# A change to a kernel

A Trainium2 kernel in raw Bass. Each change is traced through the code before it is run; then its result is given, and at the end why.

## The inputs

From the reference program:

~~~python
D_MODEL = 1024
BATCH = 1
SEQ = 256
DEPTH = 1
N_META = 16
GDN_HEADS = 8
GDN_DK = 128
GDN_DV = 128
CONV_WIDTH = 4
CHUNK = 64
ATT_HEADS = 8
ATT_KV_HEADS = 2
ATT_HD = 128
ATT_GROUP = ATT_HEADS // ATT_KV_HEADS
IDX_HEADS = 8
IDX_HD = 64
TOPK_MAX = 256
Q_BLOCK = 128
ROPE_THETA = 10000.0
D_FF = 4 * D_MODEL
EPS = 1e-6
GDN_QK_W = GDN_HEADS * GDN_DK
GDN_V_W = GDN_HEADS * GDN_DV
ATT_Q_W = ATT_HEADS * ATT_HD
ATT_KV_W = ATT_KV_HEADS * ATT_HD
SPLITS = (GDN_QK_W, GDN_QK_W, GDN_V_W, GDN_V_W, GDN_HEADS, GDN_HEADS,
          ATT_Q_W, ATT_KV_W, ATT_KV_W, IDX_HEADS * IDX_HD, IDX_HD, IDX_HEADS,
          D_MODEL, D_MODEL)
N_IN = sum(SPLITS)
GRID_W = 64
CTX_LEN = 256
N_HEADS = 8
HEAD_DIM = D_MODEL // 16
QK_W = N_HEADS * 2 * HEAD_DIM
V_W = N_HEADS * 2 * HEAD_DIM
ATTN_SCALE = HEAD_DIM ** -0.5
ROT_FREQS = HEAD_DIM // 4
ROPE_BASE = 10000.0
LAMBDA_STD = 0.1
F_GROUPS = 4
F_GROUP_DIM = D_MODEL // 8
F_W = F_GROUPS * F_GROUP_DIM
Q_OFF = 0
K_OFF = Q_OFF + QK_W
def setup_inputs(seed=0):
    out = dict(first_inputs(seed))
    for name, value in second_inputs(seed + 1).items():
        if name != "x":
            out[name + "_2"] = value
    return out
def setup_inputs(seed=0):
    import zlib
    import numpy as np
    out = dict(_drawn_inputs(seed))
    spreads = {}
    factors = {'gdn_norm': 3.819,
     'post_mix_norm': 3.606,
     'pre_mlp_norm': 4.044,
     'post_mlp_norm': 4.626,
     'ctx_2': 3.254,
     'b_mod_2': 4.923,
     'norm1_g_2': 8.0,
     'norm2_g_2': 8.0,
     'lam_q1_2': 64.0,
     'lam_k1_2': 8.0,
     'lam_q2_2': 8.0,
     'lam_k2_2': 7.838,
     'subln_g_2': 44.262,
     'b_router_group_2': 8.0,
     'b_router_expert_2': 25.706,
     'final_g_2': 23.389}
    for name, (base, spread) in spreads.items():
        noise = np.random.default_rng([zlib.crc32(name.encode()), seed]).standard_normal(out[name].shape)
        drawn = base * np.exp(spread * noise) if base else spread * noise
        out[name] = __import__('jax').numpy.asarray(drawn.astype(out[name].dtype))
    for name, factor in factors.items():
        out[name] = (out[name] * factor).astype(out[name].dtype)
    return out
~~~

## The kernel

This version passes the check below. Parts that the changes do not touch are left out, as marked.

~~~python
import math
from contextlib import ExitStack
import concourse.bass as bass
import numpy as np
from concourse import mybir
D = 1024
KT = D // 128
META = 16
SEQ = 256
T = META + SEQ
H = 8
CH = 128
# ... lines 13 to 24 left out
N_EXP = 16
LAM_INIT = 0.8 - 0.6 * math.exp(-0.0)
EH = D // 2
NGRP = 4
PAIRS = N_EXP // 2
CAP = 64
UNIT_COLS = 256
SLOTS = 6
# ... lines 33 to 43 left out
    at, out = 0, {}
# ... lines 45 to 93 left out
    for units, before in (((("up", 0), ("up", 1)), ("mod", 11)), ((("k2", 0), ("q2", 0)), ("mod", 16)), ((("gate2a", 1),), ("mod", 18))):
# ... lines 95 to 98 left out
USED = weight_order()
ORDER = stream_order(USED) + [("av", 0)]
CONV_UNITS = 12
SPLIT_KINDS = ("gk", "gq", "gv", "gz", "aq", "ak", "iq", "gate_a", "bg", "gate_b", "bd", "wo", "up", "down", "q2", "k2", "v2", "f2", "gate2a", "ao", "gate2f", "fo", "wo2")
FILLERS = (("gz", 0), ("gz", 1))
PLAIN_UNITS = (("gk", 0),) + FILLERS
CONV_SPLIT = CONV_UNITS - 1
SPLIT_UNITS = [unit for unit in USED if unit[0] in SPLIT_KINDS and unit not in PLAIN_UNITS]
SPLIT = {unit: d for d, unit in enumerate(SPLIT_UNITS)}
# ... lines 108 to 114 left out
SINGLE_UNITS = EXPERT_UNITS // 2
assert EXPERT_SLOTS >= EXPERT_UNITS and len(EARLY) + len(MIDDLE) <= EXPERT_UNITS
STAGGER = 48
# ... lines 118 to 123 stand in the diff
        self.eng, self.sem, self.n = eng, sem, 0
    def __call__(self, ins):
        self.n += 1
# ... lines 127 to 129 left out
class Banks:
    def __init__(self, full, free):
        self.full, self.free = full, free
        self.turn, self.filled, self.freed = 0, [0] * 8, [0] * 8
        self.at, self.full_when, self.free_when = {}, {}, {}
    def take(self, name, drains, bank=None):
# ... lines 136 to 138 left out
        before = self.freed[bank]
        self.freed[bank] += drains
        self.at[name] = bank
# ... lines 142 to 144 left out
        bank = self.at[name]
# ... lines 146 to 148 left out
def build(nc, stream, h_in, ctx_in, c1_in, c2_in, sm_in, ws_in, wr_in, lam_in, out):
    f32 = mybir.dt.float32
    ALU, ACT, AX = mybir.AluOpType, mybir.ActivationFunctionType, mybir.AxisListType.X
    mul, add, sub = ALU.mult, ALU.add, ALU.subtract
    top = ExitStack()
    with top:
        def sb(stack, name, *shape):
            return stack.enter_context(nc.sbuf_tensor(name, list(shape), f32))
        def sbr(stack, name, *shape):
            return stack.enter_context(nc.sbuf_tensor(name, list(shape), mybir.dt.float32r))
        def sem(name):
            return top.enter_context(nc.semaphore(name))
        _before_ring = sb(top, "before_ring", 128, RING_LEAD)
        with ExitStack() as same:
            ring_low = sbr(same, "ring_low", 128, SLOTS, KT * UNIT_COLS)
        ring = sb(top, "ring", 128, SLOTS, KT * UNIT_COLS)
# ... lines 165 to 169 left out
        hT = sb(top, "hT", 128, KT, SEQ)
        modT = sb(top, "modT", 128, MOD_TILES, 2)
        silu_c = sb(top, "silu_c", 128, KT, QUAD + 2 * MOD_GROUP - 2)
        with ExitStack() as same:
            yb_low = sbr(same, "yb_low", 128, D)
# ... lines 175 to 179 left out
        rB = sb(top, "rB", 128, T)
        root = sb(top, "root", 128, T)
# ... lines 182 to 189 left out
        def small(name):
            a, w = SM[name]
            return sm[:, a:a + w]
        ident, upper = cst("ident"), cst("upper")
        ones, eps = sb(top, "ones", 128, 128)[:, :], sb(top, "eps", 128, 1)[:, :]
        dense = ExitStack()
        with ExitStack() as same:
# ... lines 197 to 203 stand in the diff
            with ExitStack() as same:
                nT_low = sbr(same, "nT_low", 128, KT, PITCH)[:, :, 0:T]
            nT = sb(mixer, "nT", 128, KT, PITCH)[:, :, 0:T]
            nT_high = sbr(mixer, "nT_high", 128, KT, PITCH)[:, :, 0:T]
            _behind_nT = sb(mixer, "behind_nT", 128, 16)
            with ExitStack() as same:
                nT_rest = sbr(same, "nT_rest", 128, KT, T)
            with ExitStack() as same:
                low = sb(same, "low", 128, NSYS, 128)
            with ExitStack() as same:
                y_gdn_low = sbr(same, "y_gdn_low", 128, H, SEQ)
# ... lines 215 to 235 left out
            with ExitStack() as m:
# ... lines 237 to 240 left out
                _before_merged_high = sb(m, "before_merged_high", 128, 4 * HALF_LINE)
                with ExitStack() as same:
                    merged_high = sbr(same, "merged_high", 128, KT, SEQ)
                y_gdn_high = sbr(m, "y_gdn_high", 128, H, SEQ)
# ... lines 245 to 253 left out
                lmask = sb(m, "lmask", 128, 2, T)
                prob = sb(m, "prob", 128, 2, T)
# ... lines 256 to 262 stand in the diff
                ak = sb(m, "ak", 128, KV_HEADS, T)
                y_dsa_high = sbr(m, "y_dsa_high", 128, H, SEQ)
        with ExitStack() as m:
# ... lines 266 to 270 left out
            up = sbr(m, "up", 128, FT, 2, SEQ)
# ... lines 272 to 274 left out
            nMs = sbr(m, "nMs", 128, KT, 2, SEQ)
# ... lines 276 to 278 left out
        with ExitStack() as m:
# ... lines 280 to 290 left out
            v2 = sb(m, "v2", 128, 4, D)
# ... lines 292 to 312 left out
        with ExitStack() as m:
# ... lines 314 to 316 left out
            mix2 = h2tok[:, :, :].rearrange("p a (b n) -> p (a b) n", n=SEQ)
# ... lines 318 to 322 left out
            pick = sbr(m, "pick", 128, 2, 4 * CAP)
            pick_again = sb(m, "pick_again", 128, 2, 2 * CAP)
            spread = sbr(m, "spread", 128, SEQ)
# ... lines 326 to 328 left out
            with ExitStack() as same:
                yb_high = sbr(same, "yb_high", 128, D)
            yb = sb(m, "yb", 128, D)
            sg = sb(m, "sg", 128, EH)
            hid_rows = sb(m, "hid_rows", 128, EH)
            hid = sb(m, "hid", 128, 4, 2 * CAP)
            unit_step = sb(m, "unit_step", 128, N_EXP)
# ... lines 336 to 342 stand in the diff
        h2 = c1[:, h2_at:h2_at + KT * SEQ].rearrange("p (k n) -> p k n", n=SEQ)
        sq2 = h2
        h2tok_high = c1_rounded[:, h2_at:h2_at + 2 * D].rearrange("p (q n) -> p q n", q=2)
# ... lines 346 to 350 left out
        banks = Banks([sem(f"bank_full{b}") for b in range(8)], [sem(f"bank_free{b}") for b in range(8)])
# ... lines 352 to 362 left out
        act_step, dve_step, out_stored = sem("act_step"), sem("dve_step"), sem("out_stored")
        block = top.enter_context(nc.Block())
        def ring_unit(g):
# ... lines 366 to 371 stand in the diff
            s, n = split_place(d)
            eng.wait_ge(unit_used[s], n)
        def unit_done(kind, u):
# ... lines 375 to 403 left out
        def full(eng, name):
            eng.wait_ge(*banks.full_when[name])
# ... lines 406 to 408 left out
        def emptied(eng, name, but=0):
            eng.wait_ge(banks.free[banks.at[name]], banks.free_when[name] - but)
# ... lines 411 to 416 left out
        gained_ready = sem("gained_ready")
# ... lines 418 to 422 left out
        yb_high_ready = sem("yb_high_ready")
# ... lines 424 to 427 left out
        normed_ready = sem("normed_ready")
# ... lines 429 to 464 left out
        pick_ready = sem("pick_ready")
        moe_step = sem("moe_step")
        high_ready = sem("high_ready")
        low_ready = sem("low_ready")
# ... lines 469 to 485 left out
        ys_ready = sem("ys_ready")
        scattered = sem("scattered")
        out_ready = sem("out_ready")
# ... lines 489 to 547 left out
        def _(pe):
# ... lines 549 to 558 left out
            def take(name, drains=1, bank=None):
                b, before = banks.take(name, drains, bank)
                if before:
                    pe.wait_ge(banks.free[b], before)
                return psum[b]
            def done(name, ins):
                ins.then_inc(banks.fill(name), 1)
# ... lines 566 to 569 left out
            def tiles_of_unit(kind, u, rhs, n, names, k_ready):
                s, cnt = unit(kind, u)
# ... lines 572 to 579 left out
                last.then_inc(unit_used[s], 1)
                banks.full_when[names[-1]] = (unit_used[s], cnt)
            def split_unit(kind, u, cols=UNIT_COLS):
# ... lines 583 to 589 stand in the diff
                s, cnt, d, (high_w, low_w) = split_unit(kind, u)
                dst = [take(name, drains) for name in names]
                into = [dst[j % len(names)][:, 0:n] if len(names) == 2 else dst[0][:, j * n:(j + 1) * n] for j in range(2)]
                for k in range(KT):
                    k_ready(k)
                    among(k)
                    for j in range(2):
                        w = high_w[:, k, j * 128:(j + 1) * 128]
                        first = k == 0 and (j == 0 or len(names) == 2)
                        nc.tensor.matmul(into[j], w, high_x(k), start=first, stop=False, skip_group_check=True)
                        nc.tensor.matmul(into[j], w, low_x(k), start=False, stop=False, skip_group_check=True)
                halfway()
                low_parts(d)
                for j in range(2):
                    for k in range(KT):
                        last = nc.tensor.matmul(into[j], low_w[:, k, j * 128:(j + 1) * 128], high_x(k), start=False, stop=(k == KT - 1), skip_group_check=True)
# ... lines 606 to 609 left out
            def mod_unit(u):
                s, cnt = unit("mod", u)
# ... lines 612 to 655 left out
            for t in range(0, 24, 2):
# ... lines 657 to 659 left out
                if t == 0:
                    tiles_of_unit(kind, u, gained, T, names, k_ready=lambda k: pe.wait_ge(gained_ready, k + 1))
# ... lines 662 to 982 left out
            def keys_of_stream():
                s, cnt, high_w, low_w, dst = keys_begun[0]
# ... lines 985 to 1209 left out
            pe.wait_ge(routed_ready, 2)
            dst = take("rank")
            nc.tensor.matmul(dst[:, 0:32], cst2("earlier"), rt[:, 20:22, 0:N_EXP], start=True, stop=False, skip_group_check=True)
# ... lines 1213 to 1220 stand in the diff
                for j in range(2):
                    pe.wait_ge(*expert_loaded(n, i + j, again))
                    w.append(expert_weights(n, i + j).rearrange("p (k n) -> p k n", n=cols))
# ... lines 1224 to 1230 left out
            def gather_blocks(fts, width, at=0):
                per = 512 // width
                for ft in fts:
                    b, c = (ft - at) // per, (ft - at) % per
                    dst = psum[b][:, c * width:(c + 1) * width]
                    for qt in range(2):
                        for part in (h2tok_high, h2tok_low):
                            last = nc.tensor.matmul(dst, part[:, qt, ft * 128:(ft + 1) * 128], pick[:, qt, 0:width],
                                                    start=(qt == 0 and part is h2tok_high), stop=(qt == 1 and part is h2tok_low))
# ... lines 1240 to 1246 stand in the diff
                            last = nc.tensor.matmul(psum[i][:, (ft % 4) * 2 * CAP:(ft % 4 + 1) * 2 * CAP], h2tok[:, qt, ft * 128:(ft + 1) * 128],
                                                    pick_first[:, qt, :], start=(qt == 0 and ft % 4 == 0), stop=(qt == 1 and ft % 4 == 3), skip_group_check=True)
                    last.then_inc(gathered, 1)
            def scatter(count, signal=False, first=False, fts=range(KT)):
                if fts[0] == 0:
                    pe.wait_ge(spread_ready, count + 1)
                for ft in fts:
                    if ft % 4 == 0:
                        pe.wait_ge(ys_ready, count * 2 + 1 + ft // 4)
                    for part in (yb_high, yb_low):
                        last = nc.tensor.matmul(acc[ft // 2][:, (ft % 2) * SEQ:(ft % 2 + 1) * SEQ], part[:, ft * 128:(ft + 1) * 128], spread[:, :],
                                                start=first and ft % 2 == 0 and part is yb_high, stop=False, skip_group_check=True)
                    if signal and ft % 2:
                        last.then_inc(scattered, 1)
            def rows_of_one(again, q):
                pe.wait_ge(*expert_loaded(PAIRS, 4 + q, again))
# ... lines 1263 to 1267 left out
                last.then_inc(expert_used(PAIRS, 4 + q)[0], 1)
            def expert_pass(n, again, count, gates, first=False):
                def rows_ready(k):
                    if k % 4 == 0:
                        pe.wait_ge(xs_ready, rows_taken(again) - 1 + k // 4 if n == PAIRS else k // 4 + 1)
# ... lines 1273 to 1308 left out
                elif n == PAIRS - 2:
# ... lines 1310 to 1312 left out
                for q in range(2):
# ... lines 1314 to 1317 left out
                        gather_blocks(range(4, KT), 4 * CAP, at=4)
                    if n < PAIRS:
                        half_rows(n, again, 8 + 2 * q, psum[2 + q], hid, 4, 512)
# ... lines 1321 to 1333 stand in the diff
                last = nc.tensor.matmul(psum[0][:, 0:SEQ], ones, sq2[:, k, :], start=(k == 0), stop=(k == KT - 1))
            done("ss_out", last)
        @block.sync
        def _(sp):
            for i in range(4):
                sp.dma_start(qc[:, 2 * i:2 * i + 2, :], h_in[:, 2 * i:2 * i + 2, :]).then_inc(h_loaded[i], 16)
            sp.dma_start(sm[:, :], sm_in).then_inc(sm_loaded, 16)
            for s in range(SLOTS):
                sp.dma_start(ring[:, s, :], stream[s]).then_inc(unit_loaded[s], 16)
                if s == 3:
                    sp.dma_start(c1[:, :], c1_in).then_inc(c1_loaded, 16)
            with sp.Fori(1, BASE) as i:
                for s in range(SLOTS):
                    sp.wait_ge(unit_used[s], i)
                    sp.dma_start(ring[:, s, :], stream[i * SLOTS + s]).then_inc(unit_loaded[s], 16)
            for s in range(REST):
                sp.wait_ge(unit_used[s], BASE)
                sp.dma_start(ring[:, s, :], stream[BASE * SLOTS + s]).then_inc(unit_loaded[s], 16)
            for g in range(len(AHEAD), PAIRS * EXPERT_UNITS):
                n, i = divmod(g, EXPERT_UNITS)
                slot, turn = expert_place(n, i)
                if slot - SLOTS in LATE and turn == 0:
                    sp.wait_ge(*unit_done("wo2", 3))
                else:
                    sem_used, used = expert_used(n, i)
                    sp.wait_ge(sem_used, used - 1)
                sp.dma_start(expert_weights(n, i), stream[FIRST_EXPERT + g]).then_inc(expert_loaded(n, i)[0], 16)
            extra = extra_passes(sp)
            with sp.Fori(0, extra) as x:
                first = sp.value_load(plan[0:1, bass.ds(x + MAX_EXTRA, 1)], min_val=0, max_val=(PAIRS - 1) * EXPERT_UNITS + 1)
                for i in range(SINGLE_UNITS):
                    sem_used, turn = expert_used(PAIRS, i, x)
# ... lines 1366 to 1372 stand in the diff
        def _(pool):
            pool.dma_start(wr[:, :, :], wr_in).then_inc(small_loaded, 16)
            pool.dma_start(lam[0:64, 0:4], lam_in).then_inc(small_loaded, 16)
            pool.wait_ge(nT_ready, KT)
            pool.dma_start(beside[:, :, 0:UNIT_COLS], stream[ORDER.index(("av", 0))].rearrange("p (k n) -> p k n", n=UNIT_COLS)).then_inc(beside_loaded, 16)
            for at, n, name in ((UNIT_COLS, 16, "gba"), (UNIT_COLS + 16, 8, "iw")):
# ... lines 1379 to 1387 left out
            for n, (l, g) in enumerate(LEVEL_ITEMS[:-4]):
                if n == 2:
                    for h in range(H):
                        pool.wait_ge(decay_exp_ready, h + 1)
                        pool.wait_ge(*banks.full_when[("KQ", h)])
                        nc.gpsimd.tensor_copy(egl[:, 2 * h:2 * h + 2], scr[:, h % 2, 256:512].rearrange("p (a b) -> p a b", b=128)[:, :, 127])
                        nc.gpsimd.tensor_tensor(qc[:, h, META:T], qc[:, h, META:T], scr[:, h % 2, 256:512], mul).then_inc(gpsimd_product, 1)
                    pool.wait_ge(*banks.full_when[("GB", H - 1)])
                    nc.gpsimd.memset(inv[:, :, :], 0.0).then_inc(cleared_ready, 1)
                    emptied(pool, ("GB", H - 1))
                if n >= 2:
                    pool.wait_ge(*banks.full_when[("P", n - 2)])
# ... lines 1400 to 1407 left out
            pool.dma_start(hT[:, :, :], h_in[:, :, META:T]).then_inc(res_loaded, 16)
# ... lines 1409 to 1435 left out
        def _(act):
            step = Steps(act, act_step)
            A = nc.scalar.activation
            def evac(name, dst, width, scale=1.0):
# ... lines 1440 to 1442 left out
                A(dst, src, ACT.Copy, scale=scale).then_inc(free(name), 1)
            def evac_mod(u):
                if u == MOD_GROUPS[MOD_AT[u]][1] - 1:
                    evac(("mod_row", u), mod_rows[:, MOD_AT[u] % MOD_SLOTS, :], UNIT_COLS)
# ... lines 1447 to 1449 left out
            def highs(end):
                for d in range(highs_done[0], end):
                    s, n = split_place(d)
# ... lines 1453 to 1459 stand in the diff
            def rms_root(name, n, dst, width=D):
                A(dst, full(act, name)[:, 0:n], ACT.Sqrt, bias=eps, scale=1.0 / width).then_inc(free(name), 1)
            act.wait_ge(ones_ready, 1)
# ... lines 1463 to 1466 left out
            rms_root("ss_in", T, root[:, :])
            act.wait_ge(sm_loaded, 16)
            A(a1[:, :, :], small("c").rearrange("p (k n) -> p k n", n=2), ACT.Sigmoid).then_inc(sig_ready, 1)
            highs(1)
            for k in range(KT):
                act.wait_ge(nT_ready, k + 1)
                A(nT_high[:, k, :], nT[:, k, :], ACT.Copy).then_inc(nT_high_ready, 1)
            highs(2)
            def l2_square(i):
# ... lines 1476 to 1478 left out
                if i >= 2:
                    act.wait_ge(*banks.full_when[("l2", i - 2)])
                A(dst if i < H else dst.rearrange("p (a b) -> p a b", b=SEQ), src, ACT.Square).then_inc(sq_ready, 1)
            def tap(t):
                kind, j = CONV_TILES[t]
                if t < 2:
                    act.wait_ge(gained_ready, KT + t + 1)
                A(conv_dst(t), full(act, (kind, j))[:, 0:T], ACT.Copy, scale=sm[:, tap_at(t, 0):tap_at(t, 0) + 1]).then_inc(tap_ready, 1)
# ... lines 1487 to 1491 left out
            def l2_roots():
# ... lines 1493 to 1497 left out
                for j in range(4):
                    A(sums[:, 2 * j * T:2 * (j + 1) * T], sums[:, 2 * j * T:2 * (j + 1) * T], ACT.Exp, scale=-0.5).then_inc(l2_ready, 1)
                for j in range(4):
                    A(l2_sums_of(H + j), l2_sums_of(H + j), ACT.Exp, scale=-0.5).then_inc(l2_ready, 1)
# ... lines 1502 to 1529 left out
            for g in range(3):
# ... lines 1531 to 1536 left out
                A(av[0:rows, (g + 1) % 3, :], bank[0:rows, 0:UNIT_COLS], ACT.Copy).then_inc(free(("avgba", g)), 1)
# ... lines 1538 to 1543 left out
            def product_out(n):
                if n >= 2:
                    act.wait_ge(*banks.full_when[("QT", n - 2)])
                    if LEVEL_ITEMS[n - 2][0] == 0:
                        emptied(act, ("QT", n - 2))
                if LEVEL_ITEMS[n][0] == LEVELS - 1:
                    A(prod[64:128, n % 2, 0:256], full(act, ("P", n))[64:128, 0:256], ACT.Copy).then_inc(free(("P", n)), 1)
# ... lines 1551 to 1597 left out
            for ci in range(NCH):
                for hg in range(2):
                    evac(("vn", ci, hg), scr[:, hg, 512:1024], 512)
                if ci == 0:
                    act.wait_ge(*banks.full_when[("QT", len(LEVEL_ITEMS) - 1)])
# ... lines 1603 to 1616 left out
            for j in range(4):
                A(attn[:, 4 * j:4 * j + 4, :], attn[:, 4 * j:4 * j + 4, :], ACT.Exp, scale=-0.5).then_inc(free(("yss", j)), 1)
# ... lines 1619 to 1633 left out
            def second_gate(u):
# ... lines 1635 to 1638 left out
                A(gate[:, u % 2, :], full(act, ("gate_b", u))[:, :], ACT.Copy if u == 0 else ACT.Sigmoid).then_inc(free(("gate_b", u)), 1)
# ... lines 1640 to 1650 left out
            for n in range(len(ATT) + 4):
                if n < len(ATT):
# ... lines 1653 to 1656 left out
                    if n >= 2:
                        act.wait_ge(*banks.full_when[("pt", n - 2)])
                    A(prob[:, n % 2, 0:nkeys(qt)], lmask[:, n % 2, 0:nkeys(qt)], ACT.Exp, bias=stat[:, n % 2, 0:1],
                      accum_out=stat[:, n % 2, 1:2]).then_inc(pexp_ready, 1)
                if 2 <= n < len(ATT) + 2:
# ... lines 1662 to 1664 left out
                    if k >= 2:
                        act.wait_ge(*banks.full_when[("ao", k - 2)])
                    nt = len(key_tiles(qt))
                    A(probT[:, k % 2, 0:nt * 128], bank[:, 0:nt * 128], ACT.Copy).then_inc(free(("pt", k)), 1)
                if n >= 4:
                    qt, h = ATT[n - 4]
                    A(y_dsa_high[:, h, qt * 128:(qt + 1) * 128], full(act, ("ao", n - 4))[:, 0:128], ACT.Copy).then_inc(y_dsa_high_ready, 1)
# ... lines 1672 to 1682 left out
            def square_and_scale(name, i, gains, sq=sq, mix=mix):
                bank = full(act, name)
                A(sq[:, 2 * i:2 * i + 2, :], bank[:, :].rearrange("p (a b) -> p a b", b=SEQ), ACT.Square).then_inc(mix_sq, 1)
                for j in range(2):
# ... lines 1687 to 1692 stand in the diff
                    A(dst[:, k, :], hT[:, k, :], ACT.Square).then_inc(h_sq, 1)
            for u in range(4):
                square_and_scale(("wo", u), u, small("g_post_mix"), sq_first, mix_first)
# ... lines 1696 to 1700 left out
            rms_root("ss_mix", SEQ, root[:, 0:SEQ])
# ... lines 1702 to 1704 left out
            for k in range(KT):
                act.wait_ge(h_ready, k + 1)
                A(nMs[:, k, 0, :], hT[:, k, :], ACT.Copy, scale=small("g_pre_mlp")[:, k:k + 1]).then_inc(norm_high_ready, 1)
                A(sq_first[:, k, :], hT[:, k, :], ACT.Square).then_inc(h_sq, 1)
# ... lines 1709 to 1729 left out
            for u in range(16):
                if u < 15:
                    after_unit("down", u)
                if u == 11:
                    act.wait_ge(ctx_plain_ready, 1)
                    A(hcl[:, 2, :, :], hcl_plain[:, 3, :, :], ACT.Copy).then_inc(ctx_high_ready, 1)
# ... lines 1736 to 1768 left out
            for n in range(len(ATT) + 4):
                if n < len(ATT):
                    act.wait_ge(nmax_ready, len(ATT) + n + 1)
                    if n >= 2:
                        act.wait_ge(*banks.full_when[("at2", n - 2)])
# ... lines 1774 to 1784 left out
                if 2 <= n < len(ATT) + 2:
                    k = n - 2
                    if k >= 2:
                        act.wait_ge(*banks.full_when[("o2", k - 2)])
# ... lines 1789 to 1798 left out
            for j in range(4):
                A(q2[:, 2 * j:2 * j + 2, :], q2[:, 2 * j:2 * j + 2, :], ACT.Exp, scale=-0.5).then_inc(free(("hss", j)), 1)
# ... lines 1801 to 1833 left out
            A(token_root, full(act, "squares")[:, 0:4].rearrange("p (q n) -> p q n", n=2)[:, :, 0], ACT.Sqrt, bias=eps, scale=1.0 / D).then_inc(free("squares"), 1)
            act.wait_ge(token_root_ready, 1)
            for i in range(2):
                for qt in range(2):
                    A(h2tok[:, qt, i * 512:(i + 1) * 512], full(act, ("ht", qt, i))[:, :], ACT.Copy, scale=token_root[:, qt:qt + 1]).then_inc(free(("ht", qt, i)), 1)
# ... lines 1839 to 1842 left out
            for qt in range(2):
                emptied(act, ("ht", qt, 1))
                A(h2tok_high[:, qt, :], h2tok[:, qt, :], ACT.Copy).then_inc(router_act_ready, 1)
            def expert_pass(n, again, count):
                cols = EH if n < PAIRS else EH // 2
                act.wait_ge(*expert_used(n, 3 if n < PAIRS else 1, again))
                A(sg[:, 0:cols], psum[0][:, 0:cols], ACT.Sigmoid).then_inc(sig_w1_ready, 1)
                act.wait_ge(hid_full, count + 1)
                A(hid[:, 0:cols // 128, :], psum[2][:, 0:cols].rearrange("p (k c) -> p k c", c=2 * CAP), ACT.Copy).then_inc(hid_ready, 1)
                act.wait_ge(spread_full, count + 1)
                A(spread[:, :], psum[3][:, 0:SEQ], ACT.Copy).then_inc(spread_ready, 1)
                for j in range(2):
                    rows = slice(CAP * j, CAP * (j + 1))
                    A(gate_slot[rows, :], psum[3][rows, SEQ + j:SEQ + j + 1], ACT.Copy).then_inc(gate_slot_ready, 1)
                act.wait_ge(gate_slot_ready, count * 2 + 2)
                for q in range(2):
                    act.wait_ge(*expert_used(n, 8 + 2 * q + 1 if n < PAIRS else 4 + q, again))
                    A(yb_high[:, q * 512:(q + 1) * 512], psum[2 + q][:, :], ACT.Copy, scale=gate_slot[:, 0:1]).then_inc(yb_high_ready, 1)
            for n in range(PAIRS):
                expert_pass(n, 0, n)
            extra = extra_passes(act)
            with act.Fori(0, extra) as x:
# ... lines 1865 to 1871 stand in the diff
            TT, TS, STT, CP = nc.vector.tensor_tensor, nc.vector.tensor_scalar, nc.vector.scalar_tensor_tensor, nc.vector.tensor_copy
            def split(ap, b):
                return ap.rearrange("p (a b) -> p a b", b=b)
            def over(ap, n):
                return ap.unsqueeze(1).to_broadcast([ap.shape[0], n, ap.shape[1]])
            def each(ap, n):
                return ap.unsqueeze(2).to_broadcast([ap.shape[0], ap.shape[1], n])
            def inv_rms(name, n, of=root):
                emptied(dve, name)
                step(nc.vector.reciprocal(rB[:, 0:n], of[:, 0:n]))
                step.settle()
            def scaled(dst, src, gains, n, last_sem=None):
                for k in range(KT):
                    ins = STT(dst[:, k, :], src[:, k, :], gains[:, k:k + 1], rB[:, 0:n], mul, mul)
# ... lines 1886 to 1888 left out
                        step(ins)
            lows_done = [0]
            def lows(end):
# ... lines 1892 to 1898 stand in the diff
            step(nc.vector.memset(ones[:, :], 1.0))
            step(nc.vector.memset(silu_c[:, :, :], 0.0))
            nc.vector.memset(eps, EPS).then_inc(ones_ready, 1)
            dve.wait_ge(sm_loaded, 16)
            for k in range(KT):
                dve.wait_ge(h_loaded[k // 2], 16)
                TS(gained[:, k, :], qc[:, k, :], small("g_pre_mix")[:, k:k + 1], None, mul).then_inc(gained_ready, 1)
            inv_rms("ss_in", T)
            for k in range(KT):
                STT(nT[:, k, :], qc[:, k, :], small("g_pre_mix")[:, k:k + 1], rB[:, 0:T], mul, mul).then_inc(nT_ready, 1)
            dve.wait_ge(sig_ready, 1)
            TT(silu_c[:, :, 2 * MOD_GROUP - 2:2 * MOD_GROUP], small("c").rearrange("p (k n) -> p k n", n=2), a1[:, :, :], mul).then_inc(tri_ready, 1)
            for k in range(KT):
                dve.wait_ge(nT_high_ready, k + 1)
                TT(nT_rest[:, k, :], nT[:, k, :], nT_high[:, k, :], sub).then_inc(nT_rest_ready, 1)
            for t in range(2):
                bank = full(dve, CONV_TILES[t])
                TT(bank[:, 0:T], bank[:, 0:T], rB[:, 0:T], mul).then_inc(gained_ready, 1)
# ... lines 1917 to 1935 left out
            for j in range(4):
                dve.wait_ge(l2_ready, j + 1)
                kj = kc[:, 2 * j:2 * j + 2, :]
                TT(kj, kj, split(sums[:, 2 * j * T:2 * (j + 1) * T], T), mul).then_inc(normed_ready, 1)
            for j in range(4):
                dve.wait_ge(l2_ready, 5 + j)
                q = qc[:, 2 * j:2 * j + 2, META:T]
                STT(q, q, 128.0 ** -0.5, split(l2_sums_of(H + j), SEQ), mul, mul).then_inc(normed_ready, 1)
            for g in range(3):
                at = 0 if g == 2 else 8 * (1 + g)
                TT(tok[:, 1, at:at + 8], full(dve, ("avgba", g))[:, UNIT_COLS + 8:UNIT_COLS + 16], small("dt_bias"), add).then_inc(free(("avgba", g)), 1)
# ... lines 1947 to 1956 left out
            dve.wait_ge(normed_ready, 8)
# ... lines 1958 to 1971 left out
            TS(tok[:, 6, 0:16], psum[banks.at["gct"]][:, 0:16], -1.0, None, mul).then_inc(free("gct"), 1)
# ... lines 1973 to 1978 left out
            TS(metas[:, 4, :], bank[:, 0:128], mcol[:, 0:1], 0.0, sub, ALU.min).then_inc(gate_arg_ready, 1)
# ... lines 1980 to 2011 left out
            def update_inverse(n):
                l, g = LEVEL_ITEMS[n]
                if l == LEVELS - 1:
                    corner = invT[0:64, 4 * g:4 * g + 4, 64:128]
                    TT(corner, corner, split(full(dve, ("QT", n))[0:64, 0:256], 64), sub).then_inc(free(("QT", n)), 1)
# ... lines 2017 to 2020 left out
                if l == 0:
                    emptied(dve, ("P", n))
                    step(TT(x, over(ident, w), split(prod[:, n % 2, 0:w * 128], 128), sub))
                    TT(xt, over(ident, w), split(full(dve, ("QT", n))[:, 0:w * 128], 128), sub).then_inc(free(("QT", n)), 1)
                    return
                if ("Q", n) in banks.at:
                    TT(x, x, split(full(dve, ("Q", n))[:, 0:w * 128], 128), sub).then_inc(free(("Q", n)), 1)
                TT(xt, xt, split(full(dve, ("QT", n))[:, 0:w * 128], 128), sub).then_inc(free(("QT", n)), 1)
# ... lines 2029 to 2081 left out
            TT(split(scr[:, 0, :], 128), over(metas[:, 6, :], H), each(cst("head_rows"), 128), mul).then_inc(scan_ready, 1)
            update_inverse(META_LEVELS - 1)
            for n in range(META_LEVELS, len(LEVEL_ITEMS)):
                update_inverse(n)
                if n == 10:
                    dve.wait_ge(*unit_done("gz", 1))
                    TT(nT_low[:, :, :], nT[:, :, :], nT_high[:, :, :], sub).then_inc(nT_low_ready, 1)
# ... lines 2089 to 2424 left out
            for u in range(4):
                if u < 2:
                    after_unit("wo2", u)
                for ks in (((2 * u, 2 * u + 1),) if u < 3 else ((6,), (7,))):
                    for k in ks:
                        bank = full(dve, ("wo2", u))[:, (k % 2) * SEQ:(k % 2 + 1) * SEQ] if u < 3 else full(dve, ("wo2", 3, k % 2))[:, 0:SEQ]
                        STT(hT[:, k, :], bank, modT[:, 16 + k, 0:1], hT[:, k, :], mul, add).then_inc(h_ready, 1)
                    for k in ks:
                        dve.wait_ge(h_ready, 2 * KT + k + 1)
                        TS(h2[:, k, :], hT[:, k, :], a2[:, k:k + 1], None, mul).then_inc(h2_ready, 1)
                if u == 1:
                    TT(rflat(240, 20), full(dve, "offsets")[:, 0:20], small("b_router"), add).then_inc(free("offsets"), 1)
            emptied(dve, "squares")
            nc.vector.reciprocal(token_root, token_root).then_inc(token_root_ready, 1)
# ... lines 2439 to 2462 left out
            for qt in range(2):
                STT(member[:, qt], place_in_group[:, qt, :].rearrange("p (g j) -> p g j", j=4), 2.0, each(r2(72)[:, qt, :], 4), ALU.is_lt, mul).then_inc(routed_ready, 1)
# ... lines 2465 to 2473 left out
            def gate_arguments():
# ... lines 2475 to 2480 left out
                TT(r2(80), lg, one(64), sub).then_inc(rexp_arg_ready, 1)
                now(TT(r2(144), r2(152), r2(96), mul))
                now(nc.vector.tensor_reduce(rflat(160, 2), r2(144), AX, add))
                TT(rflat(180, 2), rflat(160, 2), rflat(120, 2), sub).then_inc(rexp_arg_ready, 1)
# ... lines 2485 to 2507 left out
            def rest_of_rows(count, qs=range(2)):
                for q in qs:
                    dve.wait_ge(yb_high_ready, count * 2 + q + 1)
                    STT(yb_low[:, q * 512:(q + 1) * 512], psum[2 + q][:, :], gate_slot[:, 0:1], yb_high[:, q * 512:(q + 1) * 512], mul, sub).then_inc(ys_ready, 1)
# ... lines 2512 to 2521 left out
            def rest_of_tokens():
                for qt in range(2):
                    dve.wait_ge(router_act_ready, 2 + qt + 1)
                    TT(h2tok_low[:, qt, :], h2tok[:, qt, :], h2tok_high[:, qt, :], sub).then_inc(h2tok_low_ready, 1)
            def hidden(n, again, count):
                dve.wait_ge(sig_w1_ready, count + 1)
                cols = EH if n < PAIRS else EH // 2
                TT(sg[:, 0:cols], sg[:, 0:cols], psum[0][:, 0:cols], mul).then_inc(moe_step, 1)
                dve.wait_ge(moe_step, count + 1)
                dve.wait_ge(*expert_used(n, 7 if n < PAIRS else 3, again))
                TT(hid_rows[:, 0:cols], sg[:, 0:cols], psum[1][:, 0:cols], mul).then_inc(hid_rows_ready, 1)
# ... lines 2533 to 2557 left out
            for n in range(PAIRS):
                if n == 0:
                    picks(place_in(0), pick_first)
                    CP(rt[:, 22, 0:16], bank[:, 32:48]).then_inc(free("rank"), 1)
# ... lines 2562 to 2586 left out
            extra = extra_passes(dve)
            with dve.Fori(0, extra) as x:
# ... lines 2589 to 2593 left out
                TS(slot_of[:, :, 0:1], slot_of[:, :, 0:1], shift[:, :], None, sub).then_inc(slots_loaded, 1)
                dve.wait_ge(slots_loaded, 4 * x + 4)
                picks(lambda qt, j: slot_of[:, qt, 0:1], pick[:, :, 0:2 * CAP])
                rest_of_rows(x + (PAIRS - 1))
# ... lines 2598 to 2600 left out
                take_rows(rows_taken(x) - 2)
                hidden(PAIRS, x, x + PAIRS)
            rest_of_rows(extra + (PAIRS - 1))
# ... lines 2604 to 2612 stand in the diff
    r = np.zeros((128, 128), np.float32)
    for p in range(128):
        q = p % block
# ... lines 2616 to 2623 left out
        at, w = C1[name]
# ... lines 2625 to 2646 left out
        at, w = C2[name]
# ... lines 2648 to 2693 left out
def _smalls(x):
    c = np.zeros((128, SM_W), np.float32)
    def put(name, a):
        at, w = SM[name]
        c[:, at:at + w] = a.reshape(128, w)
    def cols(v):
# ... lines 2700 to 2710 left out
def _small_weights(x):
    w = x["w_in"][0]
    def cols(a, b):
# ... lines 2714 to 2741 left out
~~~

## The check

Each version is built for the chip and then run in the instruction-level simulator with its race detector on. The run must end, and the outputs must be finite and agree with the reference within bounds. A version can fail by a data race, a semaphore race, a deadlock, NaN or inf, wrong values, a read of memory that it has not written, or a refusal by the build. The simulator fills memory that was never written with NaN and refuses most reads of bytes that still belong to an earlier tile.

## Change 1, to the kernel above

~~~diff
--- before.py
+++ after.py
@@ -118,6 +118,7 @@
 RING_LEAD = 24
 PITCH = 320
 HALF_LINE = 32
+HIGH_SLOT = KT * UNIT_COLS + 64
 BESIDE = KT * (UNIT_COLS + 24)
 class Steps:
     def __init__(self, eng, sem):
@@ -197,7 +198,7 @@
             masked = sb(same, "masked", 128, 2, 512)
             prod = sb(same, "prod", 128, 2, 512)
             inv = sb(same, "inv", 128, NSYS, 128)
-        w_high = sbr(dense, "w_high", 128, 2, KT * UNIT_COLS)
+        w_high = sbr(dense, "w_high", 128, 2, HIGH_SLOT)
         _stagger = sb(dense, "stagger", 128, STAGGER)
         with ExitStack() as mixer:
             _before_nT = sb(mixer, "before_nT", 128, 48)
@@ -256,7 +257,6 @@
                 probT = sb(m, "probT", 128, 2, 3 * 128)
                 stat = sb(m, "stat", 128, 2, 4)
                 _stagger_dsa = sb(m, "stagger_dsa", 128, STAGGER)
-                _before_y_dsa_low = sb(m, "before_y_dsa_low", 128, HALF_LINE)
                 y_dsa_low = sbr(m, "y_dsa_low", 128, H, SEQ)
                 _behind_y_dsa_low = sb(m, "behind_y_dsa_low", 128, HALF_LINE)
                 aq = sb(m, "aq", 128, H, SEQ)
@@ -336,7 +336,7 @@
             plan = m.enter_context(nc.sbuf_tensor("plan", [128, 2 * MAX_EXTRA + 1], mybir.dt.int32))
             used_words = (KT * SEQ + 9 + 6 * 2 * CAP + SEQ + KT * 4 * CAP + D + 2 * EH + 4 * 2 * CAP
                           + N_EXP + 2 * MAX_EXTRA + 1)
-            _under_merged2 = sb(m, "under_merged2", 128, 2 * KT * UNIT_COLS + 2 * KT * SEQ + STAGGER + 16 - 272 - used_words)
+            _under_merged2 = sb(m, "under_merged2", 128, 2 * HIGH_SLOT + 2 * KT * SEQ + STAGGER + 16 - 272 - used_words)
             more = sb(m, "more", 128, MORE, KT * UNIT_COLS)
         c2 = c1[:, C2_AT:C2_AT + C2_W]
         h2_at = C2_AT + C2["rot_ax"][0]
@@ -366,6 +366,9 @@
             return g % SLOTS, g // SLOTS + 1
         def split_place(d):
             return ring_unit(ORDER.index(SPLIT_UNITS[d]))
+        def high_part(d):
+            a = HALF_LINE if SPLIT_UNITS[d][0] == "v2" else 0
+            return w_high[:, d % 2, a:a + KT * UNIT_COLS]
         def prepared_after(d):
             return min(d + 3, CONV_SPLIT if d < CONV_SPLIT else len(SPLIT_UNITS))
         def split_used(eng, d):
@@ -583,7 +586,7 @@
                 s, cnt = unit(kind, u)
                 d = SPLIT[(kind, u)]
                 pe.wait_ge(high_ready, d + 1)
-                return s, cnt, d, [w.rearrange("p (k n) -> p k n", n=cols) for w in (w_high[:, d % 2, :], ring_low[:, s, :])]
+                return s, cnt, d, [w.rearrange("p (k n) -> p k n", n=cols) for w in (high_part(d), ring_low[:, s, :])]
             def low_parts(d):
                 pe.wait_ge(low_ready, d + 1)
             def split_tiles(kind, u, high_x, low_x, n, names, k_ready=lambda k: None, halfway=lambda: None, drains=1, among=lambda k: None):
@@ -1213,8 +1216,9 @@
             pe.wait_ge(routed_ready, 3)
             done("rank", nc.tensor.matmul(dst[:, 16:48], ones, rt[:, 20:23:2, 0:N_EXP], start=False, stop=True, skip_group_check=True))
             keep_clock(idle, 2, 128)
-            for b in range(8):
-                pe.wait_ge(banks.free[b], banks.freed[b])
+            def banks_empty(bs):
+                for b in bs:
+                    pe.wait_ge(banks.free[b], banks.freed[b])
             acc = psum[4:8]
             def half_rows(n, again, i, dst, stationary, n_k, cols, k_ready=lambda k: None):
                 w = []
@@ -1240,7 +1244,10 @@
                     if c == per - 1:
                         last.then_inc(gathered, 1)
             def gather_first():
+                assert rank_bank == 1
                 for i in range(2):
+                    if i == 1:
+                        banks_empty([rank_bank])
                     for qt in range(2):
                         pe.wait_ge(pick_ready, 2 * qt + 2)
                         for ft in range(4 * i, 4 * i + 4):
@@ -1321,13 +1328,25 @@
                     else:
                         rows_of_one(again, q)
             assert at[0] == FIRST_EXPERT
+            rank_bank = banks.at["rank"]
+            banks_empty([b for b in range(8) if b != rank_bank])
             gather_first()
             for n in range(PAIRS):
                 expert_pass(n, 0, n, lambda qt: rt[:, 18 + qt, 2 * n:2 * n + 2], first=(n == 0))
             extra = extra_passes(pe)
             with pe.Fori(0, extra) as x:
                 expert_pass(PAIRS, x, x + PAIRS, lambda qt: gate_of[:, qt, :])
-            scatter(extra + (PAIRS - 1), signal=True)
+            scatter(extra + (PAIRS - 1), signal=True, fts=range(4))
+            pe.wait_ge(yb_high_ready, (extra + (PAIRS - 1)) * 2 + 2)
+            for ft in range(4, KT):
+                nc.tensor.matmul(acc[ft // 2][:, (ft % 2) * SEQ:(ft % 2 + 1) * SEQ], yb_high[:, ft * 128:(ft + 1) * 128], spread[:, :],
+                                 start=False, stop=False, skip_group_check=True)
+            pe.wait_ge(ys_ready, (extra + (PAIRS - 1)) * 2 + 2)
+            for ft in range(4, KT):
+                last = nc.tensor.matmul(acc[ft // 2][:, (ft % 2) * SEQ:(ft % 2 + 1) * SEQ], yb_low[:, ft * 128:(ft + 1) * 128], spread[:, :],
+                                        start=False, stop=False, skip_group_check=True)
+                if ft % 2:
+                    last.then_inc(scattered, 1)
             take("ss_out", bank=0)
             for k in range(KT):
                 pe.wait_ge(h_sq, 3 * KT + k + 1)
@@ -1366,7 +1385,7 @@
                     sp.wait_ge(sem_used, turn - 1)
                     sp.dma_start(expert_weights(PAIRS, i), stream[first + (FIRST_EXPERT + 2 * i)]).then_inc(expert_loaded(PAIRS, i)[0], 16)
             for i in range(4):
-                sp.wait_ge(out_ready, 2 * i + 2)
+                sp.wait_ge(out_ready, i + 1)
                 sp.dma_start(out[:, 2 * i:2 * i + 2, :], mix2[:, 2 * i:2 * i + 2, :]).then_inc(out_stored, 16)
             sp.wait_ge(out_stored, 64)
         @block.gpsimd
@@ -1453,7 +1472,7 @@
                     act.wait_ge(unit_loaded[s], 16 * n)
                     if d >= 2:
                         split_used(act, d - 2)
-                    A(w_high[:, d % 2, :], ring[:, s, :], ACT.Copy).then_inc(high_ready, 1)
+                    A(high_part(d), ring[:, s, :], ACT.Copy).then_inc(high_ready, 1)
                     highs_done[0] = d + 1
             def after_unit(kind, u):
                 highs(prepared_after(SPLIT[(kind, u)]))
@@ -1687,6 +1706,9 @@
                     k = 2 * i + j
                     ins = A(mix[:, k, :], bank[:, j * SEQ:(j + 1) * SEQ], ACT.Copy, scale=gains[:, k:k + 1])
                 ins.then_inc(free(name), 1)
+            def gained_out(ks):
+                for k in ks:
+                    A(mix2[:, k, :], hT[:, k, :], ACT.Copy, scale=small("g_final")[:, k:k + 1]).then_inc(gained_ready, 1)
             def square_blocks(dst, chain):
                 for k in range(KT):
                     act.wait_ge(h_ready, chain * KT + k + 1)
@@ -1865,7 +1887,9 @@
                 expert_pass(PAIRS, x, x + PAIRS)
             A(warm[:, :], eps, ACT.Sqrt)
             square_blocks(sq2, 3)
+            gained_out(range(3))
             rms_root("ss_out", SEQ, root[:, 0:SEQ])
+            gained_out(range(3, KT))
         @block.vector
         def _(dve):
             step = Steps(dve, dve_step)
@@ -1892,7 +1916,7 @@
                 for d in range(lows_done[0], end):
                     dve.wait_ge(high_ready, d + 1)
                     s, _n = split_place(d)
-                    TT(ring_low[:, s, :], ring[:, s, :], w_high[:, d % 2, :], sub).then_inc(low_ready, 1)
+                    TT(ring_low[:, s, :], ring[:, s, :], high_part(d), sub).then_inc(low_ready, 1)
                     lows_done[0] = d + 1
             def after_unit(kind, u):
                 lows(prepared_after(SPLIT[(kind, u)]))
@@ -2604,9 +2628,12 @@
             for k in range(KT):
                 dve.wait_ge(scattered, k // 2 + 1)
                 STT(hT[:, k, :], psum[4 + k // 2][:, (k % 2) * SEQ:(k % 2 + 1) * SEQ], modT[:, 40 + k, 0:1], hT[:, k, :], mul, add).then_inc(h_ready, 1)
-            inv_rms("ss_out", SEQ)
-            for k in range(KT):
-                STT(mix2[:, k, :], hT[:, k, :], small("g_final")[:, k:k + 1], rB[:, 0:SEQ], mul, mul).then_inc(out_ready, 1)
+            emptied(dve, "ss_out")
+            nc.vector.reciprocal(rB[:, 0:SEQ], root[:, 0:SEQ]).then_inc(normed_ready, 1)
+            dve.wait_ge(normed_ready, 9)
+            for i in range(4):
+                dve.wait_ge(gained_ready, KT + 2 + 2 * i + 2)
+                TT(mix2[:, 2 * i:2 * i + 2, :], mix2[:, 2 * i:2 * i + 2, :], over(rB[:, 0:SEQ], 2), mul).then_inc(out_ready, 1)
 def _freqs(dim):
     return (10000.0 ** (-(np.arange(0, dim, 2) / dim))).astype(np.float32)
 def _rotation(block):
~~~

### Trace

1. Hunks in order.
   - `HIGH_SLOT = KT * UNIT_COLS + 64` is 2048 + 64 = 2112. `w_high` slots grow to it, `_before_y_dsa_low` (32 columns) goes, and `_under_merged2` is recomputed.
   - `high_part(d)` replaces `w_high[:, d % 2, :]` on PE, ACT and DVE, with a 32-column offset for `v2`.
   - The wait on all eight banks becomes `banks_empty`, with the rank bank deferred into `gather_first`.
   - The final scatter is split into ft 0..3 and a hand-written tail over `yb_high`, `yb_low`, banks 6 and 7.
   - `out_ready` thresholds become `i + 1`.
   - ACT gains `gained_out`, which writes `mix2` and increments `gained_ready`.
   - DVE ends with one reciprocal signalling `normed_ready`, then four `TT` over pairs of tiles.

2. Can the offset slice leave its slot or meet stale words? For `v2`, `a` = 32 and the slice is 32:2080, inside 2112. For all others it is 0:2048. The width stays 2048, so `"p (k n) -> p k n"` with n = 256 still gives 8 × 256. ACT writes `high_part(d)`, DVE subtracts `high_part(d)`, PE reads `high_part(d)`, all with the same d. The words read are exactly those written.

3. Does a shifted slice overlap its predecessor in a new way? Units d and d-2 share a slot, and ACT runs `split_used(act, d - 2)` first. That waits for PE's last matmul of d-2. That matmul reads `low_w`, which PE reaches only after `low_parts(d)`, so DVE's read of the high part is also past. The two slots begin at 0 and 2112, so d and d-1 never overlap. Any use of `w_high` in left-out lines cannot be examined.

4. Does the layout change disturb the expert buffers? `w_high` grows by 2 × 64 = 128 columns, 512 bytes per partition. Everything allocated above it in `dense` moves by 128. `_under_merged2` grows by 2 × 2112 - 2 × 2048 = 128 too, so `more` moves by the same amount and keeps its distance from those buffers. Inside the attention part, `y_dsa_low` moves by 128 - 32 = 96 and its neighbours follow; tensors there are reached by name. Growth is small and the total cannot be formed, as many allocations are left out.

5. Does `gather_first` write banks too early? All banks but `rank_bank` are waited to `banks.freed[b]` before it. `rank_bank` is assigned before the call, so the closure finds it. For i = 0 PE writes `psum[0]`, already empty, while DVE may still read the rank bank, which the assert makes bank 1. The Trainium skill's PSUM page states that collisions are per bank and quadrant, so banks 0 and 1 do not meet. For i = 1, `banks_empty([rank_bank])` precedes the first write. Whether `take("rank")` yields 1 depends on left-out rotation; nothing printed contradicts the assert.

6. Can that deferral deadlock, or lose the order of `h2tok`? DVE runs `picks(place_in(0), pick_first)` and then the `CP` that frees `rank`; neither needs PE's gather. PE takes `pick_ready` 2 and 4 for bank 0, then the free count. For `h2tok`, the four `("ht", qt, i)` drains were in the old wait. Any of them in bank 1 was drained before `take("rank")` returned, since `take` waits on `before`. The others are in the seven banks waited for. Both questions close.

7. Final scatter. Take extra = 1, so count = 8. `scatter(8, signal=True, fts=range(4))` waits `spread_ready` 9 and `ys_ready` 17, and signals after ft 1 and 3. PE then waits `yb_high_ready` 18, exactly ACT's total of 2 × 9, covering columns 512:1024. `yb_low` is read only after `ys_ready` 18. DVE's `rest_of_rows(extra + (PAIRS - 1))` supplies both of the `ys_ready` increments and waits on nothing from this tail. With extra = 3 the values are 22 for `yb_high_ready` and `ys_ready`, again the totals.

8. Are its sums and signals whole? Tail ft 4, 5 go to bank 6 and ft 6, 7 to bank 7, all with `start=False`, so they accumulate as the old loop did; only the order of high and low parts differs. Signals after ft 5 and ft 7 bring `scattered` to 4. DVE reads bank `4 + k // 2` at `k // 2 + 1`: at `scattered` 1 it reads bank 4 while PE works on 6 or 7. For bank 6, DVE needs 3, posted after the last write to that bank; PE's matmuls complete in program order by the TensorE page. `rest_of_rows` reads banks 2 and 3, which the tail does not write.

9. `gained_ready` counts: DVE gives 8 for `gained`, then 2 in the conv tiles, total 10 = `KT + 2`. ACT adds 8, reaching 18. DVE waits 12, 14, 16 and 18, one pair ahead of each `TT`. ACT's `tap` waits of 9 and 10 are long met, and the new increments follow the whole expert section, so no older wait can be met by them.

10. Does ACT overwrite `h2tok` while somebody still reads it? `mix2` is that memory. `square_blocks(sq2, 3)` has waited for `h_ready` up to 32, whose last increment follows `scattered` 4 on DVE. PE's gathers precede those signals in order, and DVE's `rest_of_tokens` precedes its own update. `hT` is final by then and is only read. `gained_out(range(3))` writes k 0..2 and `range(3, KT)` writes 3..7, so all eight are written once.

11. `normed_ready`: the eight earlier increments are four key and four query products. The reciprocal makes nine, and `dve.wait_ge(normed_ready, 9)` supplies the same-engine visibility that the VectorE page requires. The reciprocal follows `emptied(dve, "ss_out")`, hence ACT's `root`. `over(rB[:, 0:SEQ], 2)` is 128 × 2 × 256, matching the `mix2` pair. `gain * h * rB` equals the old product.

12. The store: each `TT` increments `out_ready` once, and SP waits 1, 2, 3, 4 for pairs 0..3. Stores are four at 16, matching `out_stored` 64. No old count of eight remains.

13. The riskiest new access is ACT's early write of `mix2` over `h2tok`; it closes through `act.wait_ge(h_ready, chain * KT + k + 1)` with chain 3. The deferred rank bank closes through `banks_empty([rank_bank])`. What remains is unseen: the rotation behind `rank_bank == 1` and the space total. The forecast is that the version passes.

Verdict before the run: it passes the check (chance of passing: 80 in 100).

### Result

The version passed the check.

## Why change 1 passed

A near version failed with a data race:

~~~text
PsumBankConflict: PSUM bank conflict (core 0): PE WRITE(bank1) and the earlier DVE READ(bank1) both use PSUM bank 1, partitions 0-31, and nothing orders them: the earlier instruction is DVE instruction #944 and engine PE is only synchronized with DVE instructions through #943.
Prior Instruction I-13046 : DVE TensorCopy out=[dt.float32@c1_set+3082:[[3314, 128], [1, 16]]] in=[dt.float32@bank1_set+32:[[512, 128], [1, 16]]]  update:S[bank_free1]++1
[cut]
~~~

From that version to this one:

~~~diff
--- before.py
+++ after.py
@@ -1245,5 +1245,8 @@
                         last.then_inc(gathered, 1)
             def gather_first():
+                assert rank_bank == 1
                 for i in range(2):
+                    if i == 1:
+                        banks_empty([rank_bank])
                     for qt in range(2):
                         pe.wait_ge(pick_ready, 2 * qt + 2)
@@ -1329,5 +1332,4 @@
             banks_empty([b for b in range(8) if b != rank_bank])
             gather_first()
-            banks_empty([rank_bank])
             for n in range(PAIRS):
                 expert_pass(n, 0, n, lambda qt: rt[:, 18 + qt, 2 * n:2 * n + 2], first=(n == 0))
~~~

The tightest place is PSUM bank 1, which holds `rank`. The change replaces the wait on all eight banks with `banks_empty([b for b in range(8) if b != rank_bank])`, so the gather into `psum[0]` may start before DVE has finished with `rank`. The pass `i == 1` writes `psum[1]`, the same bank. `if i == 1:` with `banks_empty([rank_bank])` makes PE wait for that bank's free count first.

The near version had that call after `gather_first()`. There the second pass waited on `pick_ready`, which DVE likely raises before its copy. The message fits: the earlier access is a DVE TensorCopy from bank 1, offset 32, 16 columns, with `S[bank_free1]++1`. That is `CP(rt[:, 22, 0:16], bank[:, 32:48]).then_inc(free("rank"), 1)`. It is #944, and PE was synchronized only through #943. The message also places `rank` in bank 1, agreeing with the assert.

The deciding rule is in the message and on the Trainium skill's PSUM page: two engines on one bank and quadrant must be ordered, at whatever address. The pass shows the checker accepts the order; the chip was not run.

The trace in hindsight. The forecast was right. Step 5 decided it: bank 0 is free, and `banks_empty([rank_bank])` precedes the first write to bank 1. Step 6 shows that the later wait cannot deadlock, since the copy that frees `rank` needs no gather.

One false detail, step 8: "at `scattered` 1 it reads bank 4 while PE works on 6 or 7". After that signal PE goes on to ft 2 and 3, which lie in bank 5, before banks 6 and 7; its conclusion of different banks stands.

The doubts over the assert and the space total are settled by the build. Step 3 leans on left-out lines for where `unit_used` rises, and steps 10 and 11 on left-out lines that might touch `h2tok` or `normed_ready`.

To carry over. When a wait on all PSUM banks is split so that one bank is waited for later, check that the deferred wait stands before the first write to that bank, not after the block that contains it.
